# A change to a kernel

A Trainium2 kernel in raw Bass. Each change is traced through the code before it is run; then its result is given, and at the end why.

## The inputs

From the reference program:

~~~python
D_MODEL = 1024
BATCH = 1
SEQ = 256
DEPTH = 1
D_MIX = 512
N_BRANCH = 3
GLA_HEADS = 4
GLA_DK = 64
GLA_DV = 128
GLA_RANK = 16
GLA_TAU = 16.0
GLA_CHUNK = 64
POOL_WINDOWS = (2, 4, 8, 16)
POOL_GROUPS = 4
POOL_GC = D_MIX // POOL_GROUPS
MOBA_HEADS = 8
MOBA_DH = D_MIX // MOBA_HEADS
MOBA_BLOCK = 256
MOBA_TOPK = 3
MOBA_QBLOCK = 128
D_FF = -(-8 * D_MODEL // (3 * 256)) * 256
EPS = 1e-6
NEG = -1e30
IN_SIZES = (GLA_HEADS * GLA_DK, GLA_HEADS * GLA_DK, GLA_HEADS * GLA_DV, GLA_RANK,
            GLA_HEADS * GLA_DV, D_MIX, D_MIX, D_MIX, D_MIX, N_BRANCH * D_MODEL)
D_IN = sum(IN_SIZES)
D_FF_2 = 2816
HEAD_DIM = 64
NSA_HEADS = 8
NSA_KV_GROUPS = 2
NSA_HPG = NSA_HEADS // NSA_KV_GROUPS
CMP_BLOCK = 32
CMP_STRIDE = 16
CMP_HIDDEN = 256
SEL_BLOCK = 64
SEL_TOP_N = 16
SEL_Q_BLOCK = 64
WINDOW = 512
WIN_Q_BLOCK = 128
FOX_HEADS = 8
FOX_Q_BLOCK = 128
MEM_LEN = 256
MEM_HEADS = 4
MEM_HEAD_DIM = D_MODEL // MEM_HEADS
NUM_BUCKETS = 32
MAX_DISTANCE = 128
RMS_EPS = 1e-6
def setup_inputs(seed=0):
    out = dict(first_inputs(seed))
    for name, value in second_inputs(seed + 1).items():
        if name != "x":
            out[name + "_2"] = value
    return out
def setup_inputs(seed=0):
    import zlib
    import numpy as np
    out = dict(_drawn_inputs(seed))
    spreads = {}
    factors = {'gla_b_g': 2.933,
     'ffn1_norm_2': 8.0,
     'mix_norm_2': 8.0,
     'cmp_pos_k_2': 8.0,
     'cmp_pos_v_2': 3.42,
     'mem_q_norm_2': 8.0,
     'mem_kv_norm_2': 8.0,
     'ffn2_norm_2': 23.991,
     'final_norm_2': 8.378}
    for name, (base, spread) in spreads.items():
        noise = np.random.default_rng([zlib.crc32(name.encode()), seed]).standard_normal(out[name].shape)
        drawn = base * np.exp(spread * noise) if base else spread * noise
        out[name] = __import__('jax').numpy.asarray(drawn.astype(out[name].dtype))
    for name, factor in factors.items():
        out[name] = (out[name] * factor).astype(out[name].dtype)
    return out
~~~

## The kernel

This version passes the check below. Parts that the changes do not touch are left out, as marked.

~~~python
import itertools
from contextlib import ExitStack
import numpy as np
import concourse.bass as bass
from concourse import mybir
F32 = mybir.dt.float32
F32R = mybir.dt.float32r
U8 = mybir.dt.uint8
ALU = mybir.AluOpType
ACT = mybir.ActivationFunctionType
AX = mybir.AxisListType.X
NEG = -1e30
EPS = 1e-6
T = 256
D = 1024
# ... lines 16 to 21 left out
def _cols(*spans):
    return np.concatenate([np.arange(a, b) for a, b in spans])
def weight_chunks():
    out = []
    def add(name, weight, cols, rows):
        out.append((name, weight, cols, rows))
    def halves(name, weight, rows):
        for n in range(2):
            add(f"{name}{n}", weight, _cols((512 * n, 512 * n + 512)), rows)
# ... lines 31 to 56 left out
    for n in range(4):
        add(f"gg{n}", w, _cols((2848 + 512 * n, 3360 + 512 * n)), D)
    for n in range(4):
        add(f"mkv{n}", "mem_w_kv_2", _cols((512 * n, 512 * n + 512)), D)
# ... lines 61 to 67 stand in the diff
def unit_plan():
    units, chunks, at, held = [], {}, 0, []
    for name, weight, cols, rows in weight_chunks():
# ... lines 71 to 80 stand in the diff
            at += 128 * k * n
        held = []
    return units, chunks, at
MASKS = [1, 2, 4, 8, 16, 32, 64]
C_ID, C_CM, C_INV, C_ROW, C_RST = 0, 128, 512, 576, 577
C_ALL = 577 + 256
def constants():
# ... lines 88 to 103 left out
    for qb in range(2):
# ... lines 105 to 116 left out
    sel = np.zeros((8, 8, 128), f)
    for h in range(8):
        sel[h, h] = -1
# ... lines 120 to 129 left out
    def did(self, *key):
        self.n += 1
        if Signal.counting:
            self.value[key] = self.n
        assert self.value[key] == self.n, (self.sem.name, key)
        return self.sem, 1
    def at(self, *key):
        return self.sem, self.value.get(key, 0) if Signal.counting else self.value[key]
# ... lines 138 to 140 left out
    def at(self):
        return self.sem, 16 * self.times
# ... lines 143 to 145 left out
    def wait_ge(self, sem, value):
        if self.seen.get(sem.name, 0) < value:
            self.seen[sem.name] = value
            self.e.wait_ge(sem, value)
# ... lines 150 to 155 left out
class Banks:
# ... lines 157 to 161 left out
    def take(self, ring, *key):
        first, n = (0, 4) if ring == "big" else (4, 4)
        b = first + self.turn[ring] % n
        self.turn[ring] += 1
        self.uses[b] += 1
        self.where[key] = (b, self.uses[b])
        return self.tiles[b]
    def tile(self, *key):
        return self.tiles[self.where.get(key, (4, 1))[0]]
    def empty(self, *key):
        b, n = self.where[key]
        return self.sem_out[b], n - 1
    def full(self, *key):
        b, n = self.where.get(key, (4, 0))
        return self.sem_full[b], n
    def filled(self, *key):
        return self.sem_full[self.where[key][0]], 1
    def out(self, *key):
        b, n = self.where.get(key, (4, 0))
        return self.sem_out[b], n
    def emptied(self, *key):
        return self.sem_out[self.where.get(key, (4, 0))[0]], 1
class Split:
    def __init__(self, hi, lo, first, ready, second=None):
        self.hi, self.lo, self.first, self.ready, self.second = hi, lo, first, ready, second
    def of(self, f, n):
        hi, lo, first = self.second if self.second and f >= 4 else (self.hi, self.lo, self.first)
# ... lines 189 to 191 left out
    def l(self, k):
        return self.of(k, 1)[1][:, 0, :]
PRODUCTS = {"qk": ("b", "n0"), "g1": ("s", "n0"), "gv": ("a", "n0"), "gr": ("a", "n0"), "pu": ("b", "n0"),
# ... lines 195 to 201 stand in the diff
    PRODUCTS[f"gg{_n}"] = ("a", "n3")
for _n in range(2):
    for _name, _of in (("br0", "gla"), ("br1", "pool"), ("br2", "yc"), ("wo", "mixed"), ("up1", "ofox"), ("up0", "onsa"),
                       ("mo", "y"), ("co", "co"), ("f0dn", "f0"), ("f1dn", "f1"), ("f2dn", "f2")):
        PRODUCTS[f"{_name}{_n}"] = ("a", _of)
for _n in range(11):
# ... lines 208 to 219 stand in the diff
THEN = {"moba": "yc", "fox": "sel", "sel": "win"}
def order(chunks, n_units):
    left, split = {}, [0]
# ... lines 223 to 226 left out
    def tick():
        for name in list(left):
            yield "step", name, 0, 0
            left[name] -= 1
            if not left[name]:
                del left[name]
                if name in THEN:
                    spawn(THEN[name])
    def drain(*names):
        names = names or tuple(left)
        while any(n in left for n in names):
            yield from tick()
    def spawn(name):
# ... lines 240 to 253 stand in the diff
            yield from tick()
        return mid
    def ffn(i, mid={}):
# ... lines 257 to 274 stand in the diff
    yield from do("half0_1")
    yield from split_to(AHEAD)
    yield from do("squares0")
# ... lines 278 to 286 left out
    moba = False
    for n in range(6):
        yield from product(f"gt{n}")
        if not moba and "gla" not in left:
            spawn("moba")
            moba = True
    yield from drain()
    if not moba:
        spawn("moba")
        yield from drain()
    for n in range(2):
# ... lines 298 to 304 stand in the diff
    yield from do("row2")
    yield from product("f0dn0", {10: drain})
    yield from product("f0dn1")
# ... lines 308 to 311 left out
    yield from product("f1dn0", {10: drain})
    spawn("first3")
    yield from product("f1dn1")
    yield from drain()
# ... lines 316 to 323 left out
    yield from drain("memory")
# ... lines 325 to 331 left out
    yield from drain("fox")
# ... lines 333 to 336 left out
    yield from drain("cmp", "sel", "win")
    spawn("onsa")
    yield from product("up11")
    yield from product("up00")
    spawn("y_first")
# ... lines 342 to 354 stand in the diff
    spawn("end_first")
    yield from product("f2dn1")
    yield from drain()
    yield from do("end")
def build(nc, io):
    with ExitStack() as ctx:
# ... lines 361 to 367 left out
            def new(self, name, shape, dt=F32, off=None):
                size = (int(np.prod(shape[1:])) * (1 if dt == U8 else 4) + 31) // 32 * 32
                o = self.off if off is None else off
                if off is None:
                    self.off += size
                assert max(self.off, o + size) <= limit, (name, self.off - limit)
                return nc.alloc_sbuf_tensor_at(self.tag + name, shape, dt, offset=o)
# ... lines 375 to 393 left out
        ident = cst[:, C_ID:C_ID + 128]
# ... lines 395 to 418 left out
        mixed = m1.new("mixed", [128, 2, D], off=r1)
# ... lines 420 to 422 left out
        yc = m1.new("yc", [128, 2, 512], off=gqk_off)
# ... lines 424 to 436 left out
        m2 = Region("m2_", arena)
# ... lines 438 to 440 left out
        sel = m2.new("sel", [128, 8, 128])
        ckT = m2.new("ckT", [128, 8, T], off=ck_off)
        cv = m2.new("cv", [128, 2, D], off=ck_off + 8192)
# ... lines 444 to 447 left out
        w1 = [m2.new(f"w1{i}", [128, 16, 256], off=w1_off + 16384 * i) for i in range(2)]
# ... lines 449 to 457 left out
        rel = m2.new("rel", [128, 8 * 384])
# ... lines 459 to 470 left out
        onsa, ofox = m2.new("onsa", [128, 2, 512]), m2.new("ofox", [128, 2, 512])
# ... lines 472 to 478 left out
        cm = Region("cm_", arena + 16384)
        oT_hi, oT_lo = cm.new("oT_hi", [128, 8, T], F32R), cm.new("oT_lo", [128, 8, T], F32R)
# ... lines 481 to 487 stand in the diff
            if key not in small_at:
                small_at[key] = small_top[stage]
                small_top[stage] += n
                assert small_top[stage] <= (64 if stage == "all" else 392)
            return sm[:, small_at[key]:small_at[key] + n]
# ... lines 493 to 496 left out
        def spread(ap, n):
            return ap.unsqueeze(2).to_broadcast([128, ap.shape[1], n])
        banks = [ctx.enter_context(nc.psum_tensor(f"ps{i}", [128, 512], F32)) for i in range(8)]
        ps = Banks(banks, [sem(f"bank{i}_full") for i in range(8)], [sem(f"bank{i}_out") for i in range(8)])
# ... lines 501 to 508 left out
        squared, sums, root_v, root = signal("squares"), signal("sums_of_squares"), signal("root_var"), signal("root")
# ... lines 510 to 517 left out
        peak, expd, recip = signal("row_peaks"), signal("row_exponentials"), signal("row_reciprocals")
        fox_a, fox_v, nsa_v, nsa_a = (signal(n) for n in ("fox_activations", "fox_decay", "nsa_small", "nsa_gelu"))
        tbl_v, kv_v, mem_v, mem_a = (signal(n) for n in ("table_row", "kv_scaled", "mem_small", "mem_exponentials"))
# ... lines 521 to 525 left out
        units, chunks, _ = unit_plan()
# ... lines 527 to 547 left out
        for _i in range(3):
# ... lines 549 to 555 left out
        def once(work):
            def task():
                work()
                yield from ()
            return task
# ... lines 561 to 581 left out
        def run(line, unit=None, split=None, end=None, do=None, tasks=None):
# ... lines 583 to 602 left out
        def tensor(q):
# ... lines 604 to 647 left out
            def turned(tag, f0, n, src):
                for f in range(0, n, 2):
                    s = ps.take("small", "x", tag, (f0 + f) // 2)
                    q.wait_ge(*ps.empty("x", tag, (f0 + f) // 2))
                    for i in range(2):
                        for t in range(2):
                            r = e.transpose(s[:, 256 * i + 128 * t:256 * i + 128 * t + 128],
                                            src(t)[:, 128 * (f + i):128 * (f + i) + 128], ident)
                    r.then_inc(*ps.filled("x", tag, (f0 + f) // 2))
            def half(i, n):
                m = norms[i]
                turned(m.dst, 4 * n, 4, lambda t: m.src[:, t, 512 * n:512 * n + 512])
            def across(i):
# ... lines 661 to 663 left out
                q.wait_ge(*ps.empty("across", i))
                for t in range(2):
                    r = e.matmul(s[:, 128 * t:128 * t + 128], ones[:, :], diag[:, t, :], start=True, stop=True)
                r.then_inc(*ps.filled("across", i))
# ... lines 668 to 674 stand in the diff
                q.wait_ge(*ps.empty("gla_logits"))
                q.wait_ge(*land["wg2"].at())
                q.wait_ge(*ps.out("g1", 0))
# ... lines 678 to 680 left out
                r.then_inc(*ps.filled("gla_logits"))
                for _ in range(5):
                    yield
                for pr in range(2):
                    for _ in range(4):
                        yield
                    for pair in range(4):
                        ss = [ps.take("small", "gla_level", 2 * pr + par, pair) for par in range(2)]
                        for par in range(2):
                            q.wait_ge(*ps.empty("gla_level", 2 * pr + par, pair))
# ... lines 691 to 933 left out
            def rel_bias():
# ... lines 935 to 947 left out
                e.matmul(s[0:8, :], tbl[0:33, :], hot[0:33, :], start=True, stop=True).then_inc(*ps.filled("table"))
                for _ in range(6):
                    yield
            def memory():
                for _ in range(6):
                    yield
                q.wait_ge(*land["mem"].at())
# ... lines 955 to 958 left out
            def gf_tokens():
                yield
                s = ps.take("small", "gf_tokens")
                q.wait_ge(*ps.empty("gf_tokens"))
                q.wait_ge(*ps.out("gf", 0))
# ... lines 964 to 1006 stand in the diff
                half(i, 0)
            def second(i):
# ... lines 1009 to 1012 left out
            def begin_half(n):
                q.wait_ge(*land["ident"].at())
# ... lines 1015 to 1017 left out
            def mixed_half(n):
                for t in range(2):
                    q.wait_ge(*gated.at("m", 2, n, t))
                turned("mixed", 4 * n, 4, lambda t: mixed[:, t, 512 * n:512 * n + 512])
# ... lines 1022 to 1025 left out
            def turn_yc():
                for qb in range(2):
                    q.wait_ge(*ps.out("moba", "values", qb))
                turned("yc", 0, 4, lambda t: yc[:, t, :])
            def turn_ofox():
                for qb in range(2):
                    q.wait_ge(*ps.out("fox", "values", qb))
                turned("ofox", 0, 4, lambda t: ofox[:, t, :])
            def turn_onsa():
                for qb in range(2):
                    q.wait_ge(*nsa_v.at("added", "win", qb))
# ... lines 1037 to 1042 left out
            run(q, unit=unit,
                do={"half0_0": lambda: begin_half(0), "half0_1": lambda: begin_half(1),
                    "rms0": lambda: rms(1), "rms1": lambda: rms(2),
# ... lines 1046 to 1053 stand in the diff
                       "first3": once(lambda: first(3)), "first5": once(lambda: first(5)), "first6": once(lambda: first(6)),
                       "second3": lambda: second(3), "second5": lambda: second(5), "second6": lambda: second(6)})
        def scalar(q):
            e = q.e
            def split(u):
# ... lines 1059 to 1062 left out
                e.activation(whi[u % NSPL][:, 0:k * n], raw[u % NRAW][:, 0:k * n], ACT.Copy).then_inc(*w_hi.did(u))
            def upper(tag, f0, n, scale=None):
                for f in range(f0, f0 + n, 2):
                    p2 = ps.tile("x", tag, f // 2)[:, :].rearrange("p (i t) -> p i t", i=2)
                    hi, _ = parts[tag].of(f, 2)
                    q.wait_ge(*ps.full("x", tag, f // 2))
                    if scale is None:
                        e.activation(hi, p2, ACT.Copy).then_inc(*x_hi.did(tag, f // 2))
                    else:
                        q.wait_ge(*land["cols"].at())
                        e.activation(hi[:, 0, :], p2[:, 0, :], ACT.Identity, scale=col(scale, f))
                        e.activation(hi[:, 1, :], p2[:, 1, :], ACT.Identity,
                                     scale=col(scale, f + 1)).then_inc(*x_hi.did(tag, f // 2))
            def half(i, n):
# ... lines 1077 to 1182 left out
                                     ps.tile(name, "turned", qb, b)[:, :].rearrange("p (i t) -> p i t", i=4),
# ... lines 1184 to 1216 left out
                    e.activation(PTs[qb][:, b:b + 4, :], ps.tile(name, "turned", qb, b)[:, :].rearrange("p (i t) -> p i t", i=4),
                                 ACT.Copy).then_inc(*ps.emptied(name, "turned", qb, b))
# ... lines 1219 to 1231 left out
            def cmp():
# ... lines 1233 to 1237 left out
                def copied(i):
                    q.wait_ge(*ps.full("gel", i))
                    e.activation(gel[i][:, :, :], ps.tile("gel", i)[:, 0:64].rearrange("p (f c) -> p f c", f=2)[:, :, 0:30],
                                 ACT.Copy).then_inc(*ps.emptied("gel", i))
# ... lines 1242 to 1249 left out
                for qb, n in enumerate((7, 15)):
                    q.wait_ge(*peak.at("cmp", qb))
                    e.activation(Pc[:, qb, :, 0:n], Pc[:, qb, :, 0:n], ACT.Exp).then_inc(*expd.did("cmp", qb))
                for _ in range(3):
                    yield
            def memory():
                for _ in range(6):
                    yield
                for n in range(2):
# ... lines 1259 to 1289 stand in the diff
                    q.wait_ge(*x_at(i, 0, t))
                squares(i, 0)
            def second(i):
                half(i, 1)
# ... lines 1294 to 1300 stand in the diff
                half(i, 1)
                for n in range(2):
                    for t in range(2):
                        q.wait_ge(*x_at(i, n, t))
                    squares(i, n)
            def begin():
                q.wait_ge(*ones_set.at())
                e.activation(junk[:, 0:1], ones[:, 0:1], ACT.Copy).then_inc(*warm.did())
# ... lines 1309 to 1319 left out
            def end_first():
                yield
                last_sums(0)
            def end():
                last_sums(1)
                er = small("all", 2, "end", "r")
                for t in range(2):
# ... lines 1327 to 1329 left out
                    e.activation(xe[:, t, 0:512], xrow[:, t, :], ACT.Identity,
                                 scale=er[:, t:t + 1]).then_inc(*end_a.did(t))
# ... lines 1332 to 1339 left out
            ended = {"gv": lambda: rows_out("gv", gv), "gr": out_gr, "mv": lambda: rows_out("mv", mv),
# ... lines 1341 to 1352 left out
            turns = {f"turn{i}_{c}": lambda i=i, c=c: turn(i, c) for i in range(3) for c in range(11)}
            run(q, split=split, end=ended,
                do={"begin": begin, "half0_0": lambda: half(0, 0), "half0_1": lambda: half(0, 1), "squares0": squares0,
# ... lines 1356 to 1362 stand in the diff
                       "first3": once(lambda: first(3)), "first5": once(lambda: first(5)), "first6": once(lambda: first(6)),
                       "second3": lambda: second(3), "second5": lambda: second(5), "second6": lambda: second(6), **turns})
        def vector(q):
# ... lines 1366 to 1371 left out
            def lower(tag, f0, n, scale=None):
                for f in range(f0, f0 + n, 2):
                    p2 = ps.tile("x", tag, f // 2)[:, :].rearrange("p (i t) -> p i t", i=2)
                    hi, lo = parts[tag].of(f, 2)
                    q.wait_ge(*x_hi.at(tag, f // 2))
                    if scale is None:
                        r = e.tensor_tensor(lo, p2, hi.bitcast(F32), ALU.subtract)
                    else:
                        for i in range(2):
                            r = e.scalar_tensor_tensor(
                                out=lo[:, i, :], in0=p2[:, i, :], scalar=col(scale, f + i),
                                in1=hi[:, i, :].bitcast(F32), op0=ALU.mult, op1=ALU.subtract)
                    r.then_inc(*ps.emptied("x", tag, f // 2))
            def half(i, n):
# ... lines 1386 to 1396 left out
            def norm_root(i):
# ... lines 1398 to 1400 left out
                e.tensor_tensor(m.s2, m.ss[:, 0:2], m.ss[:, 2:4], ALU.add).then_inc(*sums.did(i))
                rstd(m.r, 2, "all", i)
            def across(i):
                m = norms[i]
                q.wait_ge(*land["ident"].at())
                q.wait_ge(*root.at(i))
                if i:
                    q.wait_ge(*ps.full("across", i - 1))
# ... lines 1409 to 1411 left out
                q.wait_ge(*ps.full("across", i))
                e.tensor_copy(m.rT[:, :], ps.tile("across", i)[:, 0:T]).then_inc(*ps.emptied("across", i))
            def rest(i):
# ... lines 1415 to 1425 stand in the diff
                    e.scalar_tensor_tensor(out=out[:, 2 * i:2 * i + 2, :], in0=p2, scalar=scale if name != "qk" or i == 1 else 1.0,
                                           in1=m.wide(), op0=ALU.mult, op1=ALU.mult).then_inc(*ps.emptied(name, i))
            def few(name, n, out):
# ... lines 1429 to 1431 left out
                e.tensor_tensor(out[0:n, :], ps.tile(name, 0)[0:n, 0:T], m.rT[0:n, :],
                                ALU.mult).then_inc(*ps.emptied(name, 0))
            def out_gr():
                for t in range(2):
# ... lines 1436 to 1438 left out
                    e.tensor_tensor(g4, g4, gnw[:, :].unsqueeze(1).to_broadcast([128, 4, 128]),
                                    ALU.mult).then_inc(*gr_v.did(t))
                e.memset(pu[:, :, 0:16], 0.0).then_inc(*pu_z.did())
            def out_pu():
                for i in range(2):
                    p2 = ps.tile("pu", i)[:, :].rearrange("p (i t) -> p i t", i=2)
# ... lines 1445 to 1620 left out
                            s = ps.tile(name, "scores", qb, g)
# ... lines 1622 to 1638 left out
                                      ps.tile(name, "turned", qb, b)[:, :].rearrange("p (i t) -> p i t", i=4)
# ... lines 1640 to 1645 left out
                    out(qb, ps.tile(name, "values", qb)[:, :].rearrange("p (h d) -> p h d", h=8), rec)
# ... lines 1647 to 1650 left out
                def out(qb, s, rec):
                    o = yc[:, qb, :].rearrange("p (h d) -> p h d", h=8)
                    e.tensor_tensor(o, s, spread(rec, 64), ALU.mult).then_inc(*ps.emptied("moba", "values", qb))
# ... lines 1654 to 1667 left out
                def out(qb, s, rec):
                    o = ofox[:, qb, :].rearrange("p (h d) -> p h d", h=8)
                    e.tensor_tensor(o, s, spread(rec, 64), ALU.mult).then_inc(*ps.emptied("fox", "values", qb))
# ... lines 1671 to 1677 left out
                        s = ps.tile(name, "scores", qb, g)
# ... lines 1679 to 1691 left out
                    e.tensor_copy(PTs[qb][:, b:b + 4, :], ps.tile(name, "turned", qb, b)[:, :].rearrange("p (i t) -> p i t", i=4)
                                  ).then_inc(*ps.emptied(name, "turned", qb, b))
# ... lines 1694 to 1696 left out
                    out(qb, ps.tile(name, "values", qb)[:, :].rearrange("p (h d) -> p h d", h=8), stat_of(name, "inverse", qb))
# ... lines 1698 to 1735 left out
                        s = ps.tile("cmp", "scores", i)[:, 64 * qb:64 * qb + 64].rearrange("p (h c) -> p h c", h=4)[:, :, 0:n]
# ... lines 1737 to 1745 left out
                    e.tensor_tensor(P, P, spread(mx, n), ALU.subtract).then_inc(*peak.did("cmp", qb))
# ... lines 1747 to 1764 left out
                                      ps.tile("cmp", "turned", qb, i)[0:n, :].rearrange("p (h t) -> p h t", h=4)
# ... lines 1766 to 1771 left out
                                    ps.tile("cmp", "values", qb)[:, :].rearrange("p (h d) -> p h d", h=8), spread(cc, 64),
# ... lines 1773 to 1781 left out
                def out(qb, s, rec):
                    cc = stat_of(name, "gate", qb)
                    o = onsa[:, qb, :].rearrange("p (h d) -> p h d", h=8)
                    e.tensor_tensor(cc, rec, gf[:, qb, 16 + 8 * w:24 + 8 * w], ALU.mult).then_inc(*nsa_v.did("gate", name, qb))
                    q.wait_ge(*nsa_v.at("gate", name, qb))
                    if w or qb:
                        q.wait_ge(*(nsa_v.at("added", name, 0) if qb else nsa_v.at("added", "sel", 1)))
                    e.tensor_tensor(otmp[:, :, :], s, spread(cc, 64), ALU.mult).then_inc(*ps.emptied(name, "values", qb))
                    q.wait_ge(*ps.out(name, "values", qb))
                    q.wait_ge(*(nsa_v.at("added", "sel", qb) if w else ps.out("cmp", "values", qb)))
                    e.tensor_tensor(o, o, otmp[:, :, :], ALU.add).then_inc(*nsa_v.did("added", name, qb))
# ... lines 1793 to 1802 left out
            def memory():
# ... lines 1804 to 1809 left out
            def out_kv():
                for i in range(2):
                    s = ps.tile("kv", i)
                    p2 = s[:, :].rearrange("p (i t) -> p i t", i=2)
                    q.wait_ge(*used.at(ends["kv"]))
                    q.wait_ge(*ps.out("across", 3))
                    e.tensor_tensor(p2, p2, norms[3].wide(), ALU.mult).then_inc(*kv_v.did(i))
# ... lines 1817 to 1826 left out
                    r.then_inc(*ps.emptied("kv", i))
            def out_ksw():
                p2 = ps.tile("ksw", 0)[:, :].rearrange("p (i t) -> p i t", i=2)
# ... lines 1830 to 1860 stand in the diff
                half(i, 1)
                yield from rest(i)
            def begin():
# ... lines 1864 to 1867 left out
            def end_first():
                yield
                for t in range(2):
                    q.wait_ge(*x_at(7, 0, t))
                    q.wait_ge(*land["row3"].at())
                    e.tensor_tensor(xrow[:, t, :], x[:, t, 0:512], row[:, 0:512], ALU.mult).then_inc(*end_v.did("first", t))
            def end():
                es, e2, er = (small("all", n, "end", w) for n, w in ((4, "ss"), (2, "s2"), (2, "r")))
                for n in range(2):
                    q.wait_ge(*squared.at("end", n, 1))
                e.tensor_tensor(e2, es[:, 0:2], es[:, 2:4], ALU.add).then_inc(*sums.did("end"))
# ... lines 1879 to 1881 left out
                for t in range(2):
                    e.scalar_tensor_tensor(out=xe[:, t, 512:1024], in0=x[:, t, 512:1024], scalar=er[:, t:t + 1],
                                           in1=row[:, 512:1024], op0=ALU.mult, op1=ALU.mult).then_inc(*end_v.did("second", t))
            ended = {"qk": lambda: kept("qk", gqk, 0.125), "g1": lambda: few("g1", 16, g1T), "gr": out_gr, "pu": out_pu,
# ... lines 1886 to 1888 left out
            for n in range(2):
# ... lines 1890 to 1896 left out
                ended[f"f1dn{n}"] = lambda n=n: out_sum(3, f"f1dn{n}", n, 0.5)
                ended[f"mo{n}"] = lambda n=n: out_sum(5, f"mo{n}", n, 1.0)
# ... lines 1899 to 1905 stand in the diff
            turns = {f"turn{i}_{c}": lambda i=i, c=c: turn(i, c) for i in range(3) for c in range(11)}
            run(q, split=split, end=ended,
                do={"begin": begin, "half0_0": lambda: half(0, 0), "half0_1": lambda: half(0, 1),
# ... lines 1909 to 1915 stand in the diff
                       "first6": once(lambda: first(6)), "second3": lambda: second(3), "second5": lambda: second(5),
                       "second6": lambda: second(6), **turns})
        def gpsimd(q):
            e = q.e
            def power(y, total, n, mean, stage, *key):
                v = small(stage, n, "rstd", "v", *key)
                e.tensor_scalar(v, total, mean, EPS, ALU.mult, ALU.add).then_inc(*root_v.did("var", *key))
                q.wait_ge(*root_v.at("var", *key))
                q.wait_ge(*expo_set.at())
                e.tensor_tensor(y, v, expo[:, 0:n], ALU.pow).then_inc(*root_v.did("power", *key))
# ... lines 1926 to 1932 stand in the diff
                power(small("all", 2, "rms", i, "r"), small("all", 2, "rms", i, "s2"), 2, 1.0 / D, "all", "rms", i)
            def second(i):
                yield from rest(i)
            def memory():
# ... lines 1937 to 1939 left out
            def gla():
# ... lines 1941 to 2086 left out
    units, chunks, total = unit_plan()
# ... lines 2088 to 2117 left out
~~~

## The check

Each version is built for the chip and then run in the instruction-level simulator with its race detector on. The run must end, and the outputs must be finite and agree with the reference within bounds. A version can fail by a data race, a semaphore race, a deadlock, NaN or inf, wrong values, a read of memory that it has not written, or a refusal by the build. The simulator fills memory that was never written with NaN and refuses most reads of bytes that still belong to an earlier tile.

## Change 1, to the kernel above

~~~diff
--- before.py
+++ after.py
@@ -61,7 +61,8 @@
     halves("up1", "w_up_fox_2", 512)
     halves("up0", "w_up_nsa_2", 512)
     halves("mo", "mix_w_out_2", D)
-    halves("cq", "mem_w_q_2", D)
+    for h in range(4):
+        add(f"cq{h}", "mem_w_q_2", _cols((256 * h, 256 * h + 256)), D)
     halves("co", "mem_w_o_2", D)
     ffn("f2", "ffn2_w_gate_2", "ffn2_w_up_2", "ffn2_w_down_2")
     return out
@@ -71,10 +72,11 @@
         n = len(cols) * (2 if isinstance(weight, tuple) else 1)
         kt = min(rows // 128, max(1, UNIT // n))
         held.append([(name, k0, min(kt, rows // 128 - k0), n) for k0 in range(0, rows // 128, kt)])
-        if name in ("wo0", "mo0", "co0"):
+        if name in ("wo0", "mo0", "cq0", "co0"):
             continue
         if len(held) == 2:
-            held = [a[i:i + 2] for i in (0, 2) for a in held]
+            half = len(held[0]) // 2
+            held = [a[i:i + half] for i in (0, half) for a in held]
         for name, k0, k, n in itertools.chain(*held):
             chunks.setdefault(name, []).append(len(units))
             units.append((at, k, n, k0))
@@ -195,7 +197,7 @@
             "mq": ("b", "n0"), "mk": ("b", "n0"), "mv": ("a", "n0"), "qf": ("b", "n3"), "kf": ("b", "n3"),
             "vf": ("a", "n3"), "gf": ("s", "n3"), "kv": ("b", "n3"), "qn": ("b", "n3"), "ksw": ("b", "n3"),
             "vsw": ("a", "n3"), "mkv0": ("b", "n4"), "mkv1": ("b", "n4"), "mkv2": ("a", "n4"), "mkv3": ("a", "n4"),
-            "cq0": ("b", "n5"), "cq1": ("b", "n5")}
+            **{f"cq{h}": ("b", "n5") for h in range(4)}}
 for _n in range(6):
     PRODUCTS[f"gt{_n}"] = ("a", "n0")
 for _n in range(4):
@@ -208,12 +210,12 @@
     for _name, _of in (("f0", "n1"), ("f1", "n2"), ("f2", "n6")):
         PRODUCTS[f"{_name}gu{_n}"] = ("b", _of)
 NORMS = ("norm_mix_pre", "norm_ffn_pre", "ffn1_norm_2", "mix_norm_2", "mem_kv_norm_2", "mem_q_norm_2", "ffn2_norm_2")
-STEPS = {"gla": 25, "pool": 5, "moba": 15, "fox": 13, "cmp": 9, "sel": 8, "win": 8, "mixed_first": 1, "mixed_second": 1, "yc": 1, "onsa": 1, "rel": 8, "memory": 12, "w1": 17,
-         "gf_tokens": 2, "y_first": 1, "y_second": 1, "mem0": 4, "mem1": 4, "end_first": 2}
+STEPS = {"gla": 25, "pool": 5, "moba": 15, "fox": 13, "cmp": 9, "sel": 8, "win": 8, "mixed_first": 1, "mixed_second": 1, "yc": 1, "onsa": 1, "rel": 8, "memory": 11, "w1": 17,
+         "gf_tokens": 2, "y_first": 1, "y_second": 1, **{f"mem{h}": 4 for h in range(4)}, "end_first": 2}
 for _i in range(7):
-    STEPS[f"rest{_i}"] = 4
+    STEPS[f"rest{_i}"] = 3
 for _i in (3, 5, 6):
-    STEPS[f"first{_i}"], STEPS[f"second{_i}"] = 1, 4
+    STEPS[f"first{_i}"], STEPS[f"second{_i}"] = 1, 3
 for _i in range(3):
     for _n in range(11):
         STEPS[f"turn{_i}_{_n}"] = 3
@@ -240,14 +242,17 @@
         left[name] = STEPS[name]
     def do(name):
         yield "do", name, 0, 0
-    def product(name, mid={}):
+    def product(name, mid={}, end_first=False):
         for j, u in enumerate(chunks[name]):
             yield from split_to(u + AHEAD)
             if j in mid:
                 yield from mid[j]()
             yield "unit", name, j, u
+            if end_first and u == chunks[name][-1]:
+                yield "end", name, 0, 0
             yield from tick()
-        yield "end", name, 0, 0
+        if not end_first:
+            yield "end", name, 0, 0
     def at_once(name):
         def mid():
             spawn(name)
@@ -257,18 +262,19 @@
         for c in range(11):
             yield from product(f"f{i}gu{c}", mid if c == 0 else {})
             spawn(f"turn{i}_{c}")
-    def woven(name, then):
-        halves = [f"{name}0", f"{name}1"]
-        for j, n in ((j, n) for first in (0, 2) for n in halves for j in (first, first + 1)):
-            u = chunks[n][j]
+    def woven(halves, mid={}, then={}):
+        n = len(chunks[halves[0]]) // 2
+        for i, (name, j) in enumerate((name, j) for first in (0, n) for name in halves for j in range(first, first + n)):
+            u = chunks[name][j]
             yield from split_to(u + AHEAD)
-            yield "unit", n, j, u
+            if i in mid:
+                yield from mid[i]()
+            yield "unit", name, j, u
             yield from tick()
-            if j == 3:
-                yield "end", n, 0, 0
-                if n == halves[0] and then:
-                    spawn(then)
-        yield from drain()
+            if j == 2 * n - 1:
+                yield "end", name, 0, 0
+                if name in then:
+                    spawn(then[name])
     yield from do("begin")
     yield from do("half0_0")
     yield from split_to(0)
@@ -298,7 +304,8 @@
         for i in range(3):
             yield from product(f"br{i}{n}")
         spawn(("mixed_first", "mixed_second")[n])
-    yield from woven("wo", None)
+    yield from woven(("wo0", "wo1"))
+    yield from drain()
     yield from do("rms0")
     spawn("rest1")
     yield from ffn(0)
@@ -342,13 +349,14 @@
     yield from product("up01")
     yield from drain()
     spawn("y_second")
-    yield from woven("mo", "first5")
-    yield from product("cq0", {1: at_once("second5")})
-    spawn("mem0")
-    yield from product("cq1")
-    spawn("mem1")
-    yield from tick()
-    yield from woven("co", "first6")
+    yield from woven(("mo0", "mo1"), then={"mo0": "first5"})
+    yield from drain()
+    yield from woven(("cq0", "cq1"), {1: at_once("second5")}, {"cq0": "mem0", "cq1": "mem1"})
+    for h in (2, 3):
+        yield from product(f"cq{h}", end_first=True)
+        spawn(f"mem{h}")
+    yield from woven(("co0", "co1"), then={"co0": "first6"})
+    yield from drain()
     yield from do("row3")
     yield from ffn(2, {1: at_once("second6")})
     yield from product("f2dn0", {10: drain})
@@ -481,7 +489,7 @@
         cm.off += 8192
         cqT = cm.new("cqT", [128, 8, T])
         cP = cm.new("cP", [128, 2, 4, T])
-        cPT = cm.new("cPT", [128, 2, 8, 128])
+        cPT = cm.new("cPT", [128, 4, 4, 128])
         co = cm.new("co", [128, 2, D])
         small_at, small_top = {}, {"all": 0, "m1": 64, "m2": 64}
         def small(stage, n, *key):
@@ -668,7 +676,6 @@
             def rest(i):
                 yield
                 yield
-                yield
                 across(i)
             def gla():
                 s = ps.take("small", "gla_logits")
@@ -964,43 +971,36 @@
                 for t in range(2):
                     r = e.transpose(s[:, 32 * t:32 * t + 32], gfT[0:32, 128 * t:128 * t + 128], ident[0:32, 0:32])
                 r.then_inc(*ps.filled("gf_tokens"))
-            def mem_heads(g):
+            def mem_head(h):
+                s = ps.take("small", "mem", "scores", h)
+                q.wait_ge(*ps.empty("mem", "scores", h))
+                q.wait_ge(*ps.out(f"cq{h}", 0))
+                q.wait_ge(*ps.out("mkv1", 1))
                 for qb in range(2):
-                    s = ps.take("small", "mem", "scores", g, qb)
-                    q.wait_ge(*ps.empty("mem", "scores", g, qb))
-                    q.wait_ge(*ps.out(f"cq{g}", 1))
-                    q.wait_ge(*ps.out("mkv1", 1))
-                    for i in range(2):
-                        for k in range(2):
-                            f = 2 * (2 * g + i) + k
-                            r = e.matmul(s[:, 256 * i:256 * i + 256], cqT[:, f, 128 * qb:128 * qb + 128], ckT[:, f, :],
-                                         start=k == 0, stop=k == 1)
-                    r.then_inc(*ps.filled("mem", "scores", g, qb))
-                yield
+                    for f in range(2 * h, 2 * h + 2):
+                        r = e.matmul(s[:, 256 * qb:256 * qb + 256], cqT[:, f, 128 * qb:128 * qb + 128], ckT[:, f, :],
+                                     start=f == 2 * h, stop=f > 2 * h)
+                r.then_inc(*ps.filled("mem", "scores", h))
+                yield
+                s = ps.take("small", "mem", "turned", h)
+                q.wait_ge(*ps.empty("mem", "turned", h))
+                q.wait_ge(*mem_a.at("exp", h))
+                for i in range(4):
+                    r = e.transpose(s[:, 128 * i:128 * i + 128], cP[:, i // 2, h, 128 * (i % 2):128 * (i % 2) + 128], ident)
+                r.then_inc(*ps.filled("mem", "turned", h))
+                yield
+                s = ps.take("small", "mem", "values", h)
+                q.wait_ge(*ps.empty("mem", "values", h))
+                q.wait_ge(*ps.out("mem", "turned", h))
+                q.wait_ge(*ps.out("mkv3", 1))
                 for qb in range(2):
-                    s = ps.take("small", "mem", "turned", g, qb)
-                    q.wait_ge(*ps.empty("mem", "turned", g, qb))
-                    q.wait_ge(*mem_a.at("exp", g, qb))
-                    for i in range(4):
-                        r = e.transpose(s[:, 128 * i:128 * i + 128],
-                                        cP[:, qb, 2 * g + i // 2, 128 * (i % 2):128 * (i % 2) + 128], ident)
-                    r.then_inc(*ps.filled("mem", "turned", g, qb))
-                yield
-                for qb in range(2):
-                    s = ps.take("small", "mem", "values", g, qb)
-                    q.wait_ge(*ps.empty("mem", "values", g, qb))
-                    q.wait_ge(*ps.out("mem", "turned", g, qb))
-                    q.wait_ge(*ps.out("mkv3", 1))
-                    for i in range(2):
-                        h = 2 * g + i
-                        for k in range(2):
-                            r = e.matmul(s[:, 256 * i:256 * i + 256], cPT[:, qb, 2 * h + k, :],
-                                         cv[:, k, 256 * h:256 * h + 256], start=k == 0, stop=k == 1)
-                    r.then_inc(*ps.filled("mem", "values", g, qb))
-                yield
-                for qb in range(2):
-                    q.wait_ge(*ps.out("mem", "values", g, qb))
-                turned("co", 4 * g, 4, lambda t: co[:, t, 512 * g:512 * g + 512])
+                    for k in range(2):
+                        r = e.matmul(s[:, 256 * qb:256 * qb + 256], cPT[:, h, 2 * qb + k, :],
+                                     cv[:, k, 256 * h:256 * h + 256], start=k == 0, stop=k == 1)
+                r.then_inc(*ps.filled("mem", "values", h))
+                yield
+                q.wait_ge(*ps.out("mem", "values", h))
+                turned("co", 2 * h, 2, lambda t: co[:, t, 256 * h:256 * h + 256])
             def first(i):
                 for t in range(2):
                     q.wait_ge(*x_at(i, 0, t))
@@ -1046,8 +1046,8 @@
                     "ofox": turn_ofox},
                 tasks={"gla": gla, "pool": pool, "moba": moba, "fox": fox, "cmp": cmp, "sel": lambda: selected(0, "sel"),
                        "win": lambda: selected(1, "win"), "rel": rel_bias,
-                       "memory": memory, "gf_tokens": gf_tokens, "mem0": lambda: mem_heads(0),
-                       "mem1": lambda: mem_heads(1), "mixed_first": once(lambda: mixed_half(0)),
+                       "memory": memory, "gf_tokens": gf_tokens, **{f"mem{h}": lambda h=h: mem_head(h) for h in range(4)},
+                       "mixed_first": once(lambda: mixed_half(0)),
                        "mixed_second": once(lambda: mixed_half(1)), "yc": once(turn_yc), "onsa": once(turn_onsa),
                        "y_first": once(lambda: y_half(0)), "y_second": once(lambda: y_half(1)),
                        "rest0": lambda: rest(0), "rest1": lambda: rest(1), "rest2": lambda: rest(2),
@@ -1259,31 +1259,27 @@
                     half(4, n)
                     squares(4, n)
                     yield
-                for _ in range(3):
+                for _ in range(2):
                     yield
             def gf_tokens():
                 yield
                 q.wait_ge(*ps.full("gf_tokens"))
                 e.activation(gf[:, :, :], ps.tile("gf_tokens")[:, 0:64].rearrange("p (t c) -> p t c", t=2),
                              ACT.Sigmoid).then_inc(*ps.emptied("gf_tokens"))
-            def mem_heads(g):
+            def mem_head(h):
+                s, mx, total = ps.tile("mem", "scores", h), small("m2", 2, "mem", "peak", h), small("m2", 2, "mem", "sums", h)
+                q.wait_ge(*mem_v.at("peak", h))
                 for qb in range(2):
-                    s = ps.tile("mem", "scores", g, qb)
-                    p2 = s[:, :].rearrange("p (i t) -> p i t", i=2)
-                    mx, total = small("m2", 2, "mem", "peak", g, qb), small("m2", 2, "mem", "sums", g, qb)
-                    q.wait_ge(*mem_v.at("peak", g, qb))
-                    for i in range(2):
-                        r = e.activation(cP[:, qb, 2 * g + i, :], p2[:, i, :], ACT.Exp, bias=mx[:, i:i + 1],
-                                         accum_out=total[:, i:i + 1])
-                    r.then_inc(*mem_a.did("exp", g, qb))
-                yield
-                q.wait_ge(*ps.full("mem", "turned", g, 1))
-                e.activation(cPT[:, 1, 4 * g:4 * g + 4, :],
-                             ps.tile("mem", "turned", g, 1)[:, :].rearrange("p (i t) -> p i t", i=4),
-                             ACT.Copy).then_inc(*ps.emptied("mem", "turned", g, 1))
-                yield
-                yield
-                upper("co", 4 * g, 4)
+                    r = e.activation(cP[:, qb, h, :], s[:, 256 * qb:256 * qb + 256], ACT.Exp, bias=mx[:, qb:qb + 1],
+                                     accum_out=total[:, qb:qb + 1])
+                r.then_inc(*mem_a.did("exp", h))
+                yield
+                q.wait_ge(*ps.full("mem", "turned", h))
+                e.activation(cPT[:, h, :, :], ps.tile("mem", "turned", h)[:, :].rearrange("p (i t) -> p i t", i=4),
+                             ACT.Copy).then_inc(*ps.emptied("mem", "turned", h))
+                yield
+                yield
+                upper("co", 2 * h, 2)
             def first(i):
                 half(i, 0)
                 for t in range(2):
@@ -1294,7 +1290,7 @@
                 for t in range(2):
                     q.wait_ge(*x_at(i, 1, t))
                 squares(i, 1)
-                for _ in range(3):
+                for _ in range(2):
                     yield
             def rms(i):
                 half(i, 0)
@@ -1356,7 +1352,7 @@
                     "rms0": lambda: rms(1), "rms1": lambda: rms(2), "ofox": lambda: upper("ofox", 0, 4),
                     "end": end},
                 tasks={"gla": gla, "pool": pool, "moba": moba, "fox": fox, "cmp": cmp, "sel": lambda: together("sel"), "win": lambda: together("win"), "memory": memory,
-                       "gf_tokens": gf_tokens, "mem0": lambda: mem_heads(0), "mem1": lambda: mem_heads(1),
+                       "gf_tokens": gf_tokens, **{f"mem{h}": lambda h=h: mem_head(h) for h in range(4)},
                        "mixed_first": once(lambda: upper("mixed", 0, 4)), "mixed_second": once(lambda: upper("mixed", 4, 4)),
                        "yc": once(lambda: upper("yc", 0, 4)), "onsa": once(lambda: upper("onsa", 0, 4)),
                        "y_first": once(lambda: upper("y", 0, 4)), "y_second": once(lambda: upper("y", 4, 4)), "end_first": end_first,
@@ -1415,11 +1411,10 @@
                 norm_root(i)
                 yield
                 yield
-                yield
                 across(i)
-            def kept(name, out, scale=1.0):
+            def kept(name, out, scale=1.0, n=2):
                 m = norm_of(name)
-                for i in range(2):
+                for i in range(n):
                     p2 = ps.tile(name, i)[:, :].rearrange("p (i t) -> p i t", i=2)
                     q.wait_ge(*used.at(ends[name]))
                     q.wait_ge(*ps.out("across", m.i))
@@ -1830,31 +1825,24 @@
                 q.wait_ge(*used.at(ends["ksw"]))
                 q.wait_ge(*ps.out("across", 3))
                 e.tensor_tensor(ksw[:, :, :], p2, norms[3].wide(), ALU.mult).then_inc(*ps.emptied("ksw", 0))
-            def mem_heads(g):
-                for qb in range(2):
-                    p2 = ps.tile("mem", "scores", g, qb)[:, :].rearrange("p (i t) -> p i t", i=2)
-                    mx, total, rec = (small("m2", 2, "mem", w, g, qb) for w in ("peak", "sums", "inverse"))
-                    q.wait_ge(*ps.full("mem", "scores", g, qb))
-                    e.tensor_reduce(mx, p2, AX, ALU.max).then_inc(*mem_v.did("max", g, qb))
-                    q.wait_ge(*mem_v.at("max", g, qb))
-                    e.tensor_scalar(mx, mx, -1.0, None, ALU.mult).then_inc(*mem_v.did("peak", g, qb))
-                    q.wait_ge(*mem_a.at("exp", g, qb))
-                    e.reciprocal(rec, total).then_inc(*ps.emptied("mem", "scores", g, qb))
-                yield
-                q.wait_ge(*ps.full("mem", "turned", g, 0))
-                e.tensor_copy(cPT[:, 0, 4 * g:4 * g + 4, :],
-                              ps.tile("mem", "turned", g, 0)[:, :].rearrange("p (i t) -> p i t", i=4)
-                              ).then_inc(*ps.emptied("mem", "turned", g, 0))
-                yield
-                for qb in range(2):
-                    rec = small("m2", 2, "mem", "inverse", g, qb)
-                    o = co[:, qb, 512 * g:512 * g + 512].rearrange("p (i d) -> p i d", i=2)
-                    q.wait_ge(*ps.full("mem", "values", g, qb))
-                    q.wait_ge(*ps.out("mem", "scores", g, qb))
-                    e.tensor_tensor(o, ps.tile("mem", "values", g, qb)[:, :].rearrange("p (i d) -> p i d", i=2),
-                                    spread(rec, 256), ALU.mult).then_inc(*ps.emptied("mem", "values", g, qb))
-                yield
-                lower("co", 4 * g, 4)
+            def mem_head(h):
+                mx, total, rec = (small("m2", 2, "mem", w, h) for w in ("peak", "sums", "inverse"))
+                q.wait_ge(*ps.full("mem", "scores", h))
+                e.tensor_reduce(mx, ps.tile("mem", "scores", h)[:, :].rearrange("p (i t) -> p i t", i=2), AX,
+                                ALU.max).then_inc(*mem_v.did("max", h))
+                q.wait_ge(*mem_v.at("max", h))
+                e.tensor_scalar(mx, mx, -1.0, None, ALU.mult).then_inc(*mem_v.did("peak", h))
+                yield
+                q.wait_ge(*mem_a.at("exp", h))
+                e.reciprocal(rec, total).then_inc(*ps.emptied("mem", "scores", h))
+                yield
+                q.wait_ge(*ps.full("mem", "values", h))
+                q.wait_ge(*ps.out("mem", "scores", h))
+                e.tensor_tensor(co[:, :, 256 * h:256 * h + 256],
+                                ps.tile("mem", "values", h)[:, :].rearrange("p (i d) -> p i d", i=2),
+                                spread(rec, 256), ALU.mult).then_inc(*ps.emptied("mem", "values", h))
+                yield
+                lower("co", 2 * h, 2)
             def first(i):
                 half(i, 0)
             def second(i):
@@ -1899,7 +1887,8 @@
                 ended[f"co{n}"] = lambda n=n: out_sum(6, f"co{n}", n, 1.0)
                 ended[f"f2dn{n}"] = lambda n=n: out_sum(7, f"f2dn{n}", n, 0.5)
                 ended[f"mkv{n}"] = lambda n=n: kept(f"mkv{n}", ckT[:, 4 * n:4 * n + 4, :])
-                ended[f"cq{n}"] = lambda n=n: kept(f"cq{n}", cqT[:, 4 * n:4 * n + 4, :], 1.0 / 16)
+            for h in range(4):
+                ended[f"cq{h}"] = lambda h=h: kept(f"cq{h}", cqT[:, 2 * h:2 * h + 2, :], 1.0 / 16, 1)
             for i in range(3):
                 for c in range(11):
                     ended[f"f{i}gu{c}"] = lambda i=i, c=c: out_gu(i, c)
@@ -1909,7 +1898,7 @@
                     "rms0": lambda: rms(0), "rms1": lambda: rms(1), "ofox": lambda: lower("ofox", 0, 4),
                     "mixer2": mixer2, "end": end},
                 tasks={"gla": gla, "pool": pool, "moba": moba, "fox": fox, "cmp": cmp, "sel": lambda: selected(0, "sel"), "win": lambda: selected(1, "win"), "rel": rel_bias, "memory": memory,
-                       "mem0": lambda: mem_heads(0), "mem1": lambda: mem_heads(1), "mixed_first": once(lambda: lower("mixed", 0, 4)), "mixed_second": once(lambda: lower("mixed", 4, 4)),
+                       **{f"mem{h}": lambda h=h: mem_head(h) for h in range(4)}, "mixed_first": once(lambda: lower("mixed", 0, 4)), "mixed_second": once(lambda: lower("mixed", 4, 4)),
                        "yc": once(lambda: lower("yc", 0, 4)), "onsa": once(lambda: lower("onsa", 0, 4)),
                        "y_first": once(lambda: lower("y", 0, 4)), "y_second": once(lambda: lower("y", 4, 4)), "end_first": end_first, "rest0": lambda: rest(0), "rest1": lambda: rest(1),
                        "rest2": lambda: rest(2), "first3": once(lambda: first(3)), "first5": once(lambda: first(5)),
@@ -1926,7 +1915,7 @@
             def rest(i):
                 q.wait_ge(*sums.at(i))
                 power(norms[i].r, norms[i].s2, 2, 1.0 / D, "all", i)
-                for _ in range(3):
+                for _ in range(2):
                     yield
             def rms(i):
                 q.wait_ge(*sums.at("rms", i))
~~~

### Trace

1. Hunks in order.
- `weight_chunks`: `cq0..cq3`, 256 columns each, replace two halves of 512.
- `unit_plan`: `cq0` joins the held names; the weave uses `half = len(held[0]) // 2`.
- `PRODUCTS`: four `("b", "n5")` entries. `STEPS`: `memory` 11, `rest*` 3, `second*` 3, `mem0..mem3` 4.
- `order`: `product` gets `end_first`; `woven` takes names, mids and a spawn map; drains move to the callers; the cq/co section is rewritten.
- `cPT` goes from [128,2,8,128] to [128,4,4,128].
- tensor, scalar, vector: `mem_heads(g)` becomes `mem_head(h)`, with small-ring banks, `mem_v`, `mem_a`, `cP`, `cPT`, `co`; `kept` gets `n`; one yield leaves `rest`, scalar `memory`, scalar `second` and gpsimd `rest`.

2. Unit plan. The old `woven` ran j up to 3 for n=512 and 8 k-tiles, so kt was 2 and `UNIT // 512` is 2. `UNIT // 256` is then 4 or 5, and either gives two units; 4 gives k=4, k=4. For `cq0`,`cq1`, half=1, so the plan order is cq0_0, cq1_0, cq0_1, cq1_1. `wo`, `mo`, `co` have four units each, so half=2, giving the old slices (0,2). `cq2` and `cq3` pass alone through `chain(*held)`.

3. Does the issue order match? `woven(("cq0","cq1"))` has n=1: (cq0,0),(cq1,0),(cq0,1),(cq1,1), the same as the plan, so `split_to(u + AHEAD)` stays monotone. For n=2 the end condition `j == 2 * n - 1` is j==3, as before. The old final drain is now written after wo, mo and co. It is missing only after cq, where none is wanted.

4. Does a 256-column "b" product fill one bank? Two feature tiles of 256 tokens make 512 fp32 columns, 2 KiB, one bank. The tensor `unit` body is left out. `out_ksw` consumes only `("ksw", 0)` with the same two-tile view, so one-bank "b" products exist. `kept(..., 1)` releases `(cq_h, 0)` only. Weaving cq0 and cq1 keeps them on different banks of the big ring, so neither start flag can clear the other's bits.

5. Is n5's second half issued before cq0_1 reads f=4..7? At i=1, `at_once("second5")` spawns and ticks before cq1_0: step 1. The tick after cq1_0 is step 2 and the tick after cq0_1 is step 3. The half is issued at step 1, ahead of cq0_1. Vector runs `norm_root` in step 1, then two yields, then `across(5)` in step 3. `end cq0` follows step 3, so the vector wait `ps.out("across", m.i)` in `kept` follows its own increment. The yields leave exactly three steps on vector. Scalar `second` has two yields: three steps. Gpsimd `rest` also has two.

6. Does the earlier `across` create a cycle? Tensor `across` needs the diagonal that vector makes in its matching step; vector needs `root`, which gpsimd gives in step 1 from `sums`, produced in vector step 1. No link reaches a later step. For `memory`, scalar has 6+2+2 yields, which is 11 steps. The tensor tail (955 to 958), vector body and gpsimd body are left out, so their exact count is not visible; a tail calling the shortened `rest(4)` would fit 11.

7. Memory-head timetable. T1 follows cq1_1: mem0 scores. T2 follows cq2_0: mem0 turned, mem1 scores. T3 follows cq2_1: mem0 values, mem1 turned. T4 follows cq3_0: mem0 co-turn, mem1 values, mem2 scores. T5 follows cq3_1: mem1 co-turn, mem2 turned. T6 follows co0_0: mem2 values, mem3 scores. T7: mem2 co-turn, mem3 turned. T8: mem3 values. T9: mem3 co-turn. Co reads f0,1 first at co0_0 (ready T4), f2,3 at co0_1 (T5), f4,5 at co0_2 and f6,7 at co0_3, both after T9. Each co-turn precedes its reader on the tensor queue.

8. Small ring, naming the four slots A to D. T1 A. T2 B, C. T3 D, A. T4 B, C, D. T5 A, B. T6 C, D. T7 A, B. T8 C. T9 D.
- T3 A needs mem0 scores released: vector reciprocal at T2.
- T4 B needs mem0 turned released (scalar T2), C mem1 scores (vector T3), D mem0 values (vector T3).
- T5 A needs mem1 turned (scalar T3), B the co transpose lowered at vector T4.
- T6 C needs vector T4, D vector T5. T7 A needs vector T5, B scalar T5. T8 C needs vector T6. T9 D needs vector T7.
Every release lies in an earlier tick, and each bank's next use waits for it, so increments from scalar and vector on one `bank_out` cannot mix.

9. Cross-engine order inside a tick, T4 as the middle trip. Vector runs mem0 `lower` (waits scalar `upper`, scalar's first T4 work), then mem1's product (waits tensor values 1), then mem2's maximum (waits tensor scores 2). Tensor scores 2 wait for `ps.out("cq2", 0)`. `end_first` puts `kept(cq2)` before T3 on vector, and it needs only unit cq2_1. Scalar's mem2 exp waits on vector's peak after that lower. No loop. At T1, mem0 needs only cq0; cq1's end comes after it on vector and is first needed at T2.

10. Data of one head. Scores: f in 2h, 2h+1, `start=f == 2 * h`; the qb=1 group starts after the qb=0 group has finished. The Trainium skill's PSUM page says `first_mm` clears bits, not data, so qb=0's values stay. `mx[:, qb]` comes from the (i t) view with i=qb; exp fills `cP[:, qb, h, :]`. The transposes store i=2*qb+k; values read `cPT[:, h, 2 * qb + k, :]` against `cv[:, k, ...]`. Output columns 256*qb go to `co[:, qb, 256h..]`, with `spread(rec, 256)` giving [128,2,256], one reciprocal per qb.

11. Synchronisation of one head. The maximum is waited on before the in-place negation; exp waits `peak`; reciprocal waits `exp`, increments the scores release, and the product waits `ps.out("mem","scores",h)` before reading `rec`. Tensor reads `cPT` after `ps.out("mem","turned",h)`, now produced wholly by scalar. Four transposes read `cP` after the second exp's increment; the skill calls the ScalarE queue strict FIFO, so the first has completed. All closed. `tensor_tensor` has one PSUM tensor input.

12. Could the earlier `upper("co", 0, 2)` overwrite n5 while cq3 reads it? The `parts` assignment is left out. If co uses `oT_hi`, nothing conflicts. Even if it aliased, T4 writes f0,1 after cq3_0, which read f0..3, and T5's write follows cq3_1. The wait on the transposes, queued after those units, orders it.

13. Space: `cPT` stays at 2048 elements. Small columns: three names × four heads × 2 = 24, as before (three × four pairs × 2). Big ring: four cq banks in all, as before, so co meets the same rotation.

14. Weighing. No fault follows from the printed lines. The riskiest new access is the overlapped mem2/mem3 work during co against the four-bank ring, closed by step 8 and by `q.wait_ge(*ps.empty("mem", "scores", h))`. What remains is the unseen `unit` body, host packing and `memory` bodies. The forecast is a pass.

Verdict before the run: it passes the check (chance of passing: 87 in 100).

### Result

The version passed the check. It also gave the right result on a Trainium2 chip.

## Why change 1 passed

A near version deadlocked:

~~~text
DeadlockException: Deadlock detected!
simulate(): machine quiescent with 60 timeline(s) still parked — deadlock:
  core 0 I-10846: parked on SemWait { wait: SyncWait { sync_type: semaphore, id: 131, ant_name: Some("root_diagonal"), wait_mode: sem_ge_imm, wait_value: Some(6), wait_reg: None }, receive_overhead_ns: 29 }
  core 0 I-12657: parked on SemWait { wait: SyncWait { sync_type: semaphore, id: 127, ant_name: Some("sums_of_squares"), wait_mode: sem_ge_imm, wait_value: Some(9), wait_reg: None }, receive_overhead_ns: 35 }
[cut]
~~~

From that version to this one (the hunks that bear on the fault; 4 others are left out):

~~~diff
--- before.py
+++ after.py
@@ -211,10 +211,10 @@
         PRODUCTS[f"{_name}gu{_n}"] = ("b", _of)
 NORMS = ("norm_mix_pre", "norm_ffn_pre", "ffn1_norm_2", "mix_norm_2", "mem_kv_norm_2", "mem_q_norm_2", "ffn2_norm_2")
-STEPS = {"gla": 25, "pool": 5, "moba": 15, "fox": 13, "cmp": 9, "sel": 8, "win": 8, "mixed_first": 1, "mixed_second": 1, "yc": 1, "onsa": 1, "rel": 8, "memory": 12, "w1": 17,
+STEPS = {"gla": 25, "pool": 5, "moba": 15, "fox": 13, "cmp": 9, "sel": 8, "win": 8, "mixed_first": 1, "mixed_second": 1, "yc": 1, "onsa": 1, "rel": 8, "memory": 11, "w1": 17,
          "gf_tokens": 2, "y_first": 1, "y_second": 1, **{f"mem{h}": 4 for h in range(4)}, "end_first": 2}
 for _i in range(7):
-    STEPS[f"rest{_i}"] = 4
+    STEPS[f"rest{_i}"] = 3
 for _i in (3, 5, 6):
-    STEPS[f"first{_i}"], STEPS[f"second{_i}"] = 1, 4
+    STEPS[f"first{_i}"], STEPS[f"second{_i}"] = 1, 3
 for _i in range(3):
     for _n in range(11):
@@ -268,9 +271,9 @@
                 yield from mid[i]()
             yield "unit", name, j, u
+            yield from tick()
             if j == 2 * n - 1:
                 yield "end", name, 0, 0
-            yield from tick()
-            if j == 2 * n - 1 and name in then:
-                spawn(then[name])
+                if name in then:
+                    spawn(then[name])
     yield from do("begin")
     yield from do("half0_0")
@@ -674,5 +677,4 @@
                 yield
                 yield
-                yield
                 across(i)
             def gla():
@@ -1289,5 +1291,5 @@
                     q.wait_ge(*x_at(i, 1, t))
                 squares(i, 1)
-                for _ in range(3):
+                for _ in range(2):
                     yield
             def rms(i):
@@ -1410,5 +1412,4 @@
                 yield
                 yield
-                yield
                 across(i)
             def kept(name, out, scale=1.0, n=2):
@@ -1915,5 +1916,5 @@
                 q.wait_ge(*sums.at(i))
                 power(norms[i].r, norms[i].s2, 2, 1.0 / D, "all", i)
-                for _ in range(3):
+                for _ in range(2):
                     yield
             def rms(i):
~~~

The weak place is `end cq0`. On VectorE `kept` waits for `ps.out("across", m.i)` with norm 5, and VectorE itself makes that increment in `across(5)`. The code's rule: an engine must not wait for an increment that stands later in its own stream.

In this version `second5` is ticked by `at_once` before `cq1` unit 0, after that unit, and after `cq0` unit 1: three steps. `STEPS` gives it three, VectorE `rest` calls `across` in the third, and `yield from tick()` now stands before `yield "end", name, 0, 0` in `woven`. So the increment comes first.

In the near version the end came before the tick, after two steps, and `across(5)` was in the fourth. VectorE would park in `kept` for `cq0`. The message fits: a wait for `root_diagonal` at 6, likely TensorE in `across(5)`, whose diagonal VectorE never writes. The wait for `sums_of_squares` at 9 is likely GpSimd at norm 6: six norm sums and two rms sums precede it. The message names no engine, and the cut part may hold more. Both edits are needed: with the end after the tick but four steps, `across(5)` would still be one step late (not run).

The trace in hindsight. The forecast was right. Step 5 decided it: it counts three ticks before `end cq0` and places `across(5)` in the third, which is the point where the near version hung. One detail of step 6 is not borne out: it says that GpSimd gives `root`, but the printed `power` increments only `root_v`, and the line that increments `root` is not printed. The recount of steps 7 and 8 gives the same nine ticks and slots, and step 13's 2048 elements and 24 columns hold. Steps 4, 6 and 12 rested on left-out lines: the `unit` body, the unseen parts of `memory` and the `parts` table. Step 5 also leaned on TensorE's `second`, which is not printed, without saying so. The pass settles these doubts for the simulator, and the separate chip run gave the right result.

To carry over. When a product's end is moved against the ticks, or a task's step count changes, count the ticks before that end and check that each wait in it on the same engine's own increment comes after the step that makes it.
